# A change to a kernel

A Trainium2 kernel in raw Bass. Each change is traced through the code before it is run; then its result is given, and at the end why.

## The inputs

From the reference program:

~~~python
D_MODEL = 1024
BATCH = 1
SEQ = 512
DEPTH = 1
MEM_LEN = 256
FOX_HEADS = 8
FOX_HEAD_DIM = 64
DSA_HEADS = 8
DSA_HEAD_DIM = 64
IDX_HEADS = 8
IDX_DIM = 64
MEM_HEADS = 4
MEM_HEAD_DIM = 128
BRANCH_WIDTH = 512
N_BRANCHES = 3
D_FF = 2816
ROPE_THETA = 10000.0
Q_BLOCK = 128
TOPK_MAX = 256
EPS = 1e-6
SPLIT_SIZES = (
    BRANCH_WIDTH, BRANCH_WIDTH, BRANCH_WIDTH,
    FOX_HEADS,
    BRANCH_WIDTH, DSA_HEAD_DIM, DSA_HEAD_DIM,
    IDX_HEADS * IDX_DIM, IDX_DIM, IDX_HEADS,
    BRANCH_WIDTH,
    N_BRANCHES * D_MODEL,
)
SPLIT_POINTS = tuple(int(v) for v in np.cumsum(SPLIT_SIZES)[:-1])
D_IN = int(sum(SPLIT_SIZES))
D_MIX = D_MODEL
C_CONV = D_MIX // 2
C_POOL = D_MIX - C_CONV
CONV_HEADS = 8
CONV_WIDTH = 31
POOL_WINDOWS = (2, 4, 8, 16)
N_POOL_GROUPS = len(POOL_WINDOWS)
POOL_GROUP = C_POOL // N_POOL_GROUPS
D_IN_2 = 2 * C_CONV + C_POOL
D_FF_2 = ((8 * D_MODEL // 3 + 255) // 256) * 256
RMS_EPS = 1e-6
LN_EPS = 1e-5
_drawn_inputs = setup_inputs
def setup_inputs(seed=0):
    out = dict(first_inputs(seed))
    for name, value in second_inputs(seed + 1).items():
        if name != "x":
            out[name + "_2"] = value
    return out
def setup_inputs(seed=0):
    import zlib
    import numpy as np
    out = dict(_drawn_inputs(seed))
    spreads = {}
    factors = {'ffn1_norm': 4.72,
     'mix_norm': 4.511,
     'mem_norm': 8.0,
     'fox_q_norm': 8.0,
     'fox_k_norm': 8.0,
     'dsa_q_norm': 8.0,
     'dsa_k_norm': 8.0,
     'mem_q_norm': 8.0,
     'mem_k_norm': 8.0,
     'ffn2_norm': 6.614,
     'b_in_2': 38.186,
     'b_dw_2': 20.163,
     'ln_g_2': 84.683,
     'ln_b_2': 200.0,
     'g_mix_2': 8.0,
     's_pool_2': 8.0,
     'g_ffn_2': 8.0}
    for name, (base, spread) in spreads.items():
        noise = np.random.default_rng([zlib.crc32(name.encode()), seed]).standard_normal(out[name].shape)
        drawn = base * np.exp(spread * noise) if base else spread * noise
        out[name] = __import__('jax').numpy.asarray(drawn.astype(out[name].dtype))
    for name, factor in factors.items():
        out[name] = (out[name] * factor).astype(out[name].dtype)
    return out
~~~

## The kernel

This version passes the check below. Parts that the changes do not touch are left out, as marked.

~~~python
from contextlib import ExitStack
import numpy as np
import concourse.bass as bass
from concourse import mybir
ALU = mybir.AluOpType
ACT = mybir.ActivationFunctionType
F32 = mybir.dt.float32
F32R = mybir.dt.float32r
BF16 = mybir.dt.bfloat16
I32 = mybir.dt.int32
P = 128
D = 1024
S = 512
MEM = 256
# ... lines 15 to 18 left out
HD = 64
MHEADS = 4
FF = 2816
FC = FF // P
QB = S // P
# ... lines 24 to 35 left out
RING = 4
# ... lines 37 to 40 left out
DVE_LOWS = 4
WARM = 7
# ... lines 43 to 48 stand in the diff
U_IN = U_DN1 + N_DN
U_BR = U_IN + N_IN
U_WO = U_BR + N_BR
U_GU2 = U_WO + N_WO
U_DN2 = U_GU2 + N_GU
U_IN2 = U_DN2 + N_DN
U_WO2 = U_IN2 + N_IN2
U_GU3 = U_WO2 + N_WO2
U_DN3 = U_GU3 + N_GU
UNITS = U_DN3 + N_DN
# ... lines 59 to 72 left out
WINDOW_OF = (3, 2, 1, 0)
# ... lines 74 to 82 left out
PAIRS, IDX_PAIRS = len(ITEMS) // 2, N_IDX // 2
TURN_LAG, WEIGH_LAG = 1, 2
# ... lines 85 to 102 left out
def build(nc, T):
    ctx = ExitStack()
    with ctx:
        base = [16512]
        def at(name, shape, dt, offset=None):
            size = int(np.prod(shape[1:])) * 4
            if offset is None:
                offset = base[0]
                base[0] += size + (-size) % 32
            return nc.alloc_sbuf_tensor_at(name, shape, dt, offset=offset)
        raw_at = base[0]
        raw = at("raw_weights", [P, RING, DK * P], F32)
        wl = at("weights_low", [P, RING, DK * P], F32R, raw_at)
        wh = at("weights_high", [P, RING, DK * P], F32R)
        h = at("residual", [P, DK, S], F32)
        x_at = base[0]
        xh = at("input_high", [P, DK, S], F32R)
# ... lines 120 to 128 stand in the diff
        fk = at("fox_k", [P, 4, S], F32, big + 9 * K2)
# ... lines 130 to 135 left out
        tri = at("triangle", [P, S], F32, big + 26 * K2 + 1024)
# ... lines 137 to 151 left out
        wpool = at("pool_weights", [P, 4, P], F32, big + 28 * K2)
# ... lines 153 to 160 left out
        rstd = at("token_factor", [P, S], F32)
# ... lines 162 to 173 left out
        stat = at("softmax_stats", [P, 3, 4], F32)
# ... lines 175 to 180 stand in the diff
        def v(name, c=0):
            o = VEC_COLS[name][0] + c
            return vec[:, o:o + 1]
# ... lines 184 to 189 left out
        mem_in = at("mem_in", [P, DK, MEM], F32, big + 29 * K2)
# ... lines 191 to 201 left out
        bank = [ctx.enter_context(nc.psum_tensor(f"bank{i}", [P, S], F32)) for i in range(8)]
        sems = {}
        def sem(name):
            if name not in sems:
                sems[name] = ctx.enter_context(nc.semaphore(name))
            return sems[name]
        raw_loaded = [sem(f"raw_loaded{i}") for i in range(RING)]
        high_done, low_done, unit_done = sem("high_done"), sem("low_done"), sem("unit_done")
# ... lines 210 to 254 left out
        for c in range(8, 12):
            end = max(p for p in range(IDX_PAIRS, PAIRS) if chunk_id(2 * p) == c) + WEIGH_LAG
# ... lines 257 to 261 left out
        FINAL_ADDS = 1
# ... lines 263 to 268 stand in the diff
            return [g for g in range(GATES) if GATE_STEP[g] + 1 == n]
# ... lines 270 to 327 left out
        def _(pool):
            def low_part(u, i=None):
                pool.wait_ge(high_done, u + 1 if i is None else i * RING + (u + 1))
                pool.tensor_tensor(wl[:, u % RING, :], raw[:, u % RING, :], wh[:, u % RING, :].bitcast(F32),
                                   ALU.subtract).then_inc(low_done, 1)
            def low_parts(first, end):
                start, stop = -(-first // RING), end // RING
                for u in range(first, start * RING):
                    low_part(u)
                with pool.Fori(start, stop) as i:
                    for s in range(RING):
                        low_part(s, i)
                for u in range(stop * RING, end):
                    low_part(u)
            added_up = [0]
            def add_square(total, square):
                pool.tensor_tensor(total, total, square, ALU.add).then_inc(sem("squares_added"), 1)
                added_up[0] += 1
                pool.wait_ge(sem("squares_added"), added_up[0])
            def add_squares(name):
# ... lines 348 to 357 stand in the diff
                low_part(U_IN + j)
# ... lines 359 to 363 left out
                if IN_STEPS[i] in NORM:
                    k, n = upto_step(IN_STEPS, NORM, i), tokens(IN_STEPS[i])
                    pool.wait_ge(sem("in_square_high"), k)
                    pool.tensor_tensor(sq_low[k % 2][:, 0:n], sq_in[k % 2][:, 0:n], sq_high[k % 2][:, 0:n].bitcast(F32),
                                       ALU.subtract).then_inc(sem("in_square_low"), 1)
            for g in range(GATES):
# ... lines 370 to 374 left out
# ... lines 375 to 381 stand in the diff
                pool.tensor_tensor(tiles[8][:, :], first, conv[:, c, :], ALU.add).then_inc(sem("conv_totalled"), 1)
# ... lines 383 to 389 left out
# ... lines 390 to 396 stand in the diff
                pool.wait_ge(sem("out_gained"), m + 1)
                pool.tensor_tensor(out_t[:, m, :], out_t[:, m, :], rstd[:, :], ALU.mult).then_inc(sem("pool_out_ready"), 1)
        @block.tensor
        def _(pe):
# ... lines 401 to 405 left out
            def project(u, out, rh, rl, low_at, n=S, inside=None, behind=None, low=low_done):
                pe.wait_ge(low, low_at)
                for k in range(DK):
                    mm = products(out, u, k, rh[:, k, 0:n], rl[:, k, 0:n], k == 0, k == DK - 1)
                    if k == DK - 1:
                        mm.then_inc(unit_done, 1)
                    if k == behind:
                        inside()
            def spread_unit(u, rh, rl, low_at, first=(), held=(None,)):
                pe.wait_ge(low_done, low_at)
                for m in first or range(DK):
                    if first and m == held[0]:
                        pe.wait_ge(sem(held[1]), held[2])
                    mm = products(bank[m][:, :], u, m, rh, rl, bool(first), False)
                mm.then_inc(unit_done, 1)
            def spread_last(name, u, first, second):
                pe.wait_ge(low_done, u + 2)
                for m in range(DK):
                    mm = products(bank[m][:, :], u, m, *first, False, False)
                    if m == DK - 1:
                        mm.then_inc(unit_done, 1)
                    mm = products(bank[m][:, :], u + 1, m, *second, False, True)
                    mm.then_inc(sem(f"{name}_gathered") if m < DK - 1 else unit_done, 1)
# ... lines 429 to 463 left out
            def gate_up(name, feed, u0):
                pair_start(feed, u0, bank[0][:, :], bank[1][:, :])
                if feed == "ffn1":
                    project(u0 + 2, bank[2][:, :], xh, xl, len(FIRST) + 1, inside=lambda: sums(feed), behind=DK - 1,
                            low=sem("first_low"))
                    project(u0 + 3, bank[3][:, :], xh, xl, len(FIRST) + 2, inside=lambda: spread_factor(feed), behind=2,
                            low=sem("first_low"))
# ... lines 471 to 496 stand in the diff
# ... lines 497 to 543 left out
                        pe.wait_ge(sem("triangle_loaded"), 16)
# ... lines 545 to 560 left out
            pe.wait_ge(sem("zeroed"), 1)
# ... lines 562 to 568 stand in the diff
                    if g < 2:
                        pe.wait_ge(sem("in_taken"), len(IN_STEPS) - 2 * (g == 0))
                    for k in range(DK):
                        for part in range(3):
                            if k == 0 and part == 0:
                                pe.wait_ge(low_done, u + 1)
# ... lines 575 to 705 left out
            for f in range(N_WO - 2):
                pe.wait_ge(sem("merged_low"), f + 1)
                spread_unit(U_WO + f, mgh[:, f, :], mgl[:, f, :], U_WO + f + 1,
                            first=(6, 7, 0, 1, 2, 3, 4, 5) if f == 0 else (), held=(3, "branches_read", DK))
# ... lines 710 to 716 stand in the diff
                if c == 1:
# ... lines 718 to 731 left out
                    pe.wait_ge(sem("pool_weights_loaded"), 16)
# ... lines 733 to 736 left out
                    pe.wait_ge(sem("pool_out"), i - 1)
                pe.matmul(maps[i % 2][:, :], wpool[:, WINDOW_OF[i], :], pooled[i][:, :], start=True, stop=True
                          ).then_inc(sem("pool_mapped"), 1)
# ... lines 740 to 749 left out
                        pe.wait_ge(sem("mixed_low"), DK - k)
                    if m == 4 and k == 7:
                        pe.wait_ge(sem("pool_out"), 4)
# ... lines 753 to 786 left out
            for c in range(2):
                pe.wait_ge(sem("mixed_low"), 4 + c + 1)
                spread_unit(U_WO2 + 4 + c, wo2_high[:, c, :], wo2_low[:, c, :], U_WO2 + 4 + c + 1)
# ... lines 790 to 796 stand in the diff
                    mm = pe.matmul(bank[4][:, b:b + 1], square[:, b * P:(b + 1) * P], ones[:, 0:1],
                                   start=(first and b == 0), stop=(last and b == QB - 1), skip_group_check=True)
# ... lines 799 to 805 stand in the diff
            last_sums(tiles[0], True, False)
# ... lines 807 to 809 left out
            last_sums(tiles[DK - 1], False, True).then_inc(sem("norm_sum"), 1)
# ... lines 811 to 818 left out
        def _(act):
            def high(u, i=None):
                wait, trip = (lambda c: c) if i is None else (lambda c: i * 4 + c), u // RING + 1
                act.wait_ge(raw_loaded[u % RING], 16 * trip if i is None else i * 16 + 16 * trip)
                if u >= RING or i is not None:
                    act.wait_ge(unit_done, wait(u - RING + 1))
                act.copy(wh[:, u % RING, :], raw[:, u % RING, :]).then_inc(high_done, 1)
            def after(u, i=None):
                if u + LEAD < UNITS:
                    high(u + LEAD, i=i)
# ... lines 829 to 836 left out
            def feed_root(name, src, n=QB, count=D, bias=0):
                act.wait_ge(sem("norm_sum"), nth(name))
                act.activation(root[:, 0, 0:n], src[:, 0:n], ACT.Sqrt, bias=eps[:, bias:bias + 1], scale=1.0 / count
                               ).then_inc(sem("norm_root"), 1)
# ... lines 841 to 852 left out
            def stepped():
                n_steps = len(IN_STEPS)
                for j in range(n_steps + FLUSH):
# ... lines 856 to 889 left out
                        act.wait_ge(sem("mem_loaded"), 16)
# ... lines 891 to 899 left out
                    if 0 <= i < n_steps and IN_STEPS[i] in ROPE:
# ... lines 901 to 907 left out
                        for to in range(0, HD if kind in ("dk", "ik") else P, half):
                            of = to + (half if to % HD == 0 else -half)
# ... lines 910 to 914 left out
                    for t, step in ((ki, 0), (kd, IN_STEPS.index("dk"))):
                        if j == step + 4:
# ... lines 917 to 942 stand in the diff
                act.activation(sin[:, :], ang[:, :], ACT.Sin).then_inc(sem("sine"), 1)
# ... lines 944 to 959 stand in the diff
# ... lines 960 to 979 left out
# ... lines 980 to 986 stand in the diff
# ... lines 987 to 1056 left out
            for u in range(U_BR, U_BR + N_BR):
                if u >= U_BR + 2:
                    after(u)
                for m in range(DK):
                    if U_BR + (12 * m + 11) // DK == u:
                        act.wait_ge(sem("merge_summed"), m + 1)
                        act.copy(mgh[:, m, :], tiles[3 + m % 2][:, :]).then_inc(sem("merged_high"), 1)
                        if m + 2 < DK:
                            sigmoids(m + 2)
            for u in range(U_WO, U_GU2 - 1):
# ... lines 1067 to 1073 stand in the diff
                for b in range(STACK // 2, STACK):
# ... lines 1075 to 1082 left out
                act.wait_ge(sem("pool_mapped"), i + 1)
                act.activation(ymix_pool[:, g, :], maps[i % 2][:, :], ACT.Copy, scale=v("s_pool_2", g)
                               ).then_inc(sem("pool_out"), 1)
            def map_high(i):
                g = WINDOW_OF[i]
                act.wait_ge(sem("pool_out"), i + 1)
                act.copy(wo2_high[:, 4 + g, :], ymix_pool[:, g, :]).then_inc(sem("mixed_high"), 1)
# ... lines 1090 to 1122 left out
            for c in range(4):
                act.wait_ge(sem("ln_scaled"), c + 1)
                act.activation(ymix[:, c, :], ymix[:, c, :], ACT.Silu, bias=v("ln_b_2", c)).then_inc(sem("ln_out"), 1)
                act.wait_ge(sem("ln_out"), c + 1)
                act.copy(wo2_high[:, c, :], ymix[:, c, :]).then_inc(sem("mixed_high"), 1)
                if c in (0, 2):
                    after(U_WO2 + 2 + c // 2)
            for u in range(U_WO2 + 4, U_GU3 - 1):
# ... lines 1131 to 1137 stand in the diff
                act.wait_ge(sem("residual_added"), added("final", m))
# ... lines 1139 to 1146 left out
        def _(dve):
            owned = [0]
            def own(ins):
                owned[0] += 1
                ins.then_inc(sem("dve_own"), 1)
                dve.wait_ge(sem("dve_own"), owned[0])
# ... lines 1153 to 1188 left out
            def feed(name, gain, gathered, u_last, share, parts=True, count=DK):
                for m in range(count):
                    if m < DK - 1:
                        dve.wait_ge(sem(f"{gathered}_gathered"), m + 1)
                    else:
                        dve.wait_ge(unit_done, u_last + 1)
# ... lines 1195 to 1197 left out
                    if parts and m:
# ... lines 1199 to 1225 stand in the diff
                    if j - MEM_STEP == 12:
# ... lines 1227 to 1239 left out
                    if 0 <= i < n_steps and IN_STEPS[i] in TURN:
# ... lines 1241 to 1249 left out
                        else:
                            for b in range(QB):
                                ins = dve.tensor_tensor(forget[:, 0, b, :], src[:, b, 0:HEADS],
# ... lines 1253 to 1312 left out
            for m in range(DK):
# ... lines 1314 to 1322 left out
                low("ffn1", "ffn1_norm", m)
# ... lines 1324 to 1330 stand in the diff
# ... lines 1331 to 1337 left out
            for part in TURN_PARTS:
                own(dve.scalar_tensor_tensor(out=ang[:, :], in0=turns[:, :], scalar=-part, in1=ang[:, :],
                                             op0=ALU.mult, op1=ALU.add))
# ... lines 1341 to 1346 stand in the diff
            feed("mix", "mix_norm", "g1", U_IN - 1, 0.5)
# ... lines 1348 to 1413 left out
            for m in range(DK):
# ... lines 1415 to 1419 left out
                for n in range(3):
                    ins = dve.tensor_tensor(tiles[n][:, :], bank[3 * (m % 2) + n][:, :], gate_slot(n * DK + m),
# ... lines 1422 to 1428 left out
                                  ).then_inc(sem("merge_summed"), 1)
# ... lines 1430 to 1436 stand in the diff
                own(dve.tensor_tensor(ident_stack[:, :], ident_stack[:, :], ident[:, s * BLOCK:(s + 1) * BLOCK], ALU.add))
# ... lines 1438 to 1469 left out
            def taps():
                for c, count in DVE_TAPS.items():
                    for k in range(count):
# ... lines 1473 to 1475 left out
                        else:
                            ins = dve.scalar_tensor_tensor(out=conv[:, c, :] if k == count - 1 else total, in0=src,
# ... lines 1478 to 1489 left out
                dve.wait_ge(sem("mixed_high"), i + 1)
                dve.tensor_tensor(wo2_low_pool[:, g, :], ymix_pool[:, g, :], wo2_high[:, 4 + g, :].bitcast(F32), ALU.subtract
                                  ).then_inc(sem("mixed_low"), 1)
# ... lines 1493 to 1541 left out
            for c in range(4):
                dve.wait_ge(sem("mixed_high"), 4 + c + 1)
                dve.tensor_tensor(wo2_low[:, c, :], ymix[:, c, :], wo2_high[:, c, :].bitcast(F32), ALU.subtract
# ... lines 1545 to 1551 stand in the diff
                                         in1=h[:, DK - 1, :], op0=ALU.mult, op1=ALU.add
# ... lines 1553 to 1565 left out
def column_units(w):
    n = w.shape[1] // P
    return w.reshape(DK, P, n, P).transpose(2, 1, 0, 3).reshape(n, P, DK * P)
# ... lines 1569 to 1575 stand in the diff
    pools = np.stack([b[k, m] for k, m in POOL_HALF]).reshape(4, DK, P, P).transpose(0, 2, 1, 3)
# ... lines 1577 to 1591 left out
    order = [x for c in range(4) for x in (c, 4 + c)] + [8 + g for g in WINDOW_OF]
# ... lines 1593 to 1626 left out
    tri = np.ones((P, S), np.float32)
# ... lines 1628 to 1659 left out
~~~

## The check

Each version is built for the chip and then run in the instruction-level simulator with its race detector on. The run must end, and the outputs must be finite and agree with the reference within bounds. A version can fail by a data race, a semaphore race, a deadlock, NaN or inf, wrong values, a read of memory that it has not written, or a refusal by the build. The simulator fills memory that was never written with NaN and refuses most reads of bytes that still belong to an earlier tile.

## Change 1, to the kernel above

~~~diff
--- before.py
+++ after.py
@@ -43,6 +43,10 @@
 IN_STEPS = (["ik"] + ["fq"] * 4 + ["fk"] * 4 + ["iq", "mq", "iq", "dq"] + ["fv", "km", "vm", "dq"] * 3
             + ["fv", "km", "vm", "dk", "mq", "iq", "mq", "mq", "iq"])
 GATES = 3 * DK
+PLAIN = 4
+MIXED = FC - PLAIN
+HALF = S // 2
+D_OF, E_OF, F_OF, G_OF, B21, B22, B11, B12 = range(8)
 N_GU, N_DN, N_IN, N_BR, N_WO, N_IN2, N_WO2 = 2 * FC, FC, len(IN_STEPS) + GATES, 12, 8, 12, 8
 U_GU1 = 0
 U_DN1 = U_GU1 + N_GU
@@ -120,9 +124,18 @@
         xl = at("input_low", [P, DK, S], F32R)
         big = base[0]
         base[0] += 2 * FC * S * 4
-        hh = at("hidden_high", [P, FC, S], F32R, big)
-        hl = at("hidden_low", [P, FC, S], F32R, big + FC * S * 4)
         K2 = S * 4
+        hid_a = at("hidden_first", [P, 12, S], F32, x_at + 4 * K2)
+        hid_b = at("hidden_rest", [P, FC - 12, S], F32, big + 12 * K2)
+        hl_a = at("hidden_low_first", [P, 12, S], F32R, x_at + 4 * K2)
+        hl_b = at("hidden_low_rest", [P, FC - 12, S], F32R, big + 12 * K2)
+        hh_a = at("hidden_high_first", [P, 4, S], F32R, x_at)
+        hh_b = at("hidden_high_mid", [P, 14, S], F32R, big + 22 * K2)
+        hh_c = at("hidden_high_end", [P, 4, S], F32R, big + 39 * K2)
+        xmix = [at(f"input_mixed{k}", [P, 7, S], F32R, big + o * K2) for k, o in enumerate((0, 22, 29, 36))]
+        sums = [at(f"weight_sum{e}", [P, S], F32, big + (7 + e) * K2) for e in range(3)]
+        sum_l = [at(f"weight_sum_low{e}", [P, S], F32R, big + (7 + e) * K2) for e in range(3)]
+        sum_h = [at(f"weight_sum_high{e}", [P, S], F32R, big + o * K2) for e, o in enumerate((10, 11, 43))]
         fq = at("fox_q", [P, 4, S], F32, big)
         kd = at("dsa_k", [P, S], F32, big + 4 * K2)
         fv = at("fox_v", [P, QB, BW], F32, big + 5 * K2)
@@ -175,6 +188,9 @@
         root = at("token_root", [P, 2, QB], F32)
         t_at = base[0]
         tiles = [at(f"tile{i}", [P, S], F32) for i in range(9)]
+        xsum = [at("input_sums0", [P, 8, HALF], F32, big + 12 * K2), at("input_sums1", [P, 8, HALF], F32, t_at + 4 * K2)]
+        work = at("pair_work", [P, 2, 4, HALF], F32, t_at + 2 * K2)
+        sixth = at("pair_sixth", [P, 2, HALF], F32, t_at + 6 * K2)
         ident_h = at("identity_half", [P, P], BF16)
         mask_h = at("causal_mask_half", [P, P], BF16, big + 28 * K2 + 1536)
         assert base[0] <= 229368, base[0]
@@ -263,6 +279,17 @@
         MEM_STEP = 0
         SEARCH0 = HEADS // 2
         FORGET_STEP = 9
+        GAIN = {"ffn1": "ffn1_norm", "ffn2": "ffn2_norm", "ffn3": "g_ffn_2"}
+        def hidden(f):
+            return hid_a[:, f, :] if f < 12 else hid_b[:, f - 12, :]
+        def hidden_low(f):
+            return hl_a[:, f, :] if f < 12 else hl_b[:, f - 12, :]
+        def hidden_high(f):
+            return hh_a[:, f, :] if f < 4 else hh_b[:, f - 4, :] if f < 18 else hh_c[:, f - 18, :]
+        def before(name, count):
+            return ("g1", "g2", "g3").index(name) * count
+        def halves_of(tile):
+            return tile.rearrange("p (a n) -> p a n", n=HALF)
         def gate_unit(g):
             return U_IN + len(IN_STEPS) + g
         def gates_at(n):
@@ -348,10 +375,32 @@
                 for m in range(1, POOL_SQUARES):
                     pool.wait_ge(sem("input_square"), fed(name, m))
                     add_square(tiles[0][:, :], tiles[m][:, :])
+            def mixed_input_low(name, k):
+                pool.wait_ge(sem("mixed_high"), before(name, 4) + k + 1)
+                pool.tensor_tensor(xmix[k][:, :, HALF:], xsum[k % 2][:, 0:7, :], xmix[k][:, :, 0:HALF].bitcast(F32),
+                                   ALU.subtract).then_inc(sem("mixed_low_first"), 1)
+            def gate_up_lows(name, first, u0):
+                for u in range(first, u0 + 2 * PLAIN):
+                    low_part(u)
+                    if u in (u0 + 4, u0 + 5):
+                        mixed_input_low(name, u - u0 - 4)
+                with pool.Fori(0, MIXED // 2) as i:
+                    for c in range(2):
+                        u = u0 + 2 * (PLAIN + c)
+                        for e in range(2):
+                            pool.wait_ge(sem("sum_high"), before(name, 54) + i * 6 + (3 * c + e + 1))
+                            pool.wait_ge(sem("sums"), before(name, 72) + i * 8 + (4 * c + 2 * e + 2))
+                            pool.tensor_tensor(sum_l[e][:, :], sums[e][:, :], sum_h[e][:, :].bitcast(F32), ALU.subtract
+                                               ).then_inc(sem("sum_low"), 1)
+                        pool.wait_ge(high_done, i * 4 + (u + 2))
+                        for s in (u % RING, (u + 1) % RING):
+                            pool.tensor_tensor(wl[:, s, :], raw[:, s, :], wh[:, s, :].bitcast(F32), ALU.subtract
+                                               ).then_inc(low_done, 1)
             pool.wait_ge(sem("first_low"), len(FIRST) + DVE_LOWS - 2)
             pool.sem_inc(low_done, DVE_LOWS)
             pool.wait_ge(sem("squares_totalled"), DK - 1)
-            low_parts(DVE_LOWS, U_IN + 2)
+            gate_up_lows("g1", DVE_LOWS, U_GU1)
+            low_parts(U_DN1, U_IN + 2)
             add_squares("mix")
             pool.wait_ge(sem("squares_totalled"), totalled("mix"))
             for j in range(2, len(IN_STEPS) + 2):
@@ -375,7 +424,8 @@
                 pool.tensor_tensor(gate_slot(g), gate_slot(g), rstd[:, :], ALU.mult).then_inc(sem("gates_scaled"), 1)
             low_parts(U_BR + 3, U_GU2 + 2)
             add_squares("ffn2")
-            low_parts(U_GU2 + 2, U_IN2 + 2)
+            gate_up_lows("g2", U_GU2 + 2, U_GU2)
+            low_parts(U_DN2, U_IN2 + 2)
             add_squares("mix2")
             low_parts(U_IN2 + 2, U_IN2 + 11)
             def conv_total(first, c):
@@ -390,7 +440,8 @@
             conv_total(tiles[8][:, :], 3)
             low_parts(U_IN2 + 12, U_GU3 + 2)
             add_squares("ffn3")
-            low_parts(U_GU3 + 2, UNITS)
+            gate_up_lows("g3", U_GU3 + 2, U_GU3)
+            low_parts(U_DN3, UNITS)
             add_squares("final")
             pool.wait_ge(sem("out_factor"), 1)
             for m in range(POOL_OUT):
@@ -471,26 +522,55 @@
                 else:
                     project(u0 + 2, bank[2][:, :], xh, xl, u0 + 3, inside=lambda: spread_factor(feed), behind=1)
                     project(u0 + 3, bank[3][:, :], xh, xl, u0 + 4)
-                with pe.Fori(1, FC // 2) as i:
+                for c in range(2, PLAIN):
+                    pe.wait_ge(sem("ff_banks"), before(name, FC) + c - 1)
+                    for g in range(2):
+                        u = u0 + 2 * c + g
+                        project(u, bank[2 * (c % 2) + g][:, :], xh, xl, u + 1)
+                pe.wait_ge(sem("mixed_low_first"), before(name, 2) + 2)
+                pe.wait_ge(sem("mixed_low_last"), before(name, 2) + 2)
+                with pe.Fori(0, MIXED // 2) as i:
                     for c in range(2):
-                        pe.wait_ge(sem(f"{name}_banks"), i * 2 + (c - 1))
-                        for g in range(2):
-                            project(u0 + 2 * c + g, bank[2 * c + g][:, :], xh, xl, i * 4 + (u0 + 2 * c + g + 1))
-            def down(name, feed, u0):
-                pe.wait_ge(sem(f"{feed}_factor"), 1)
-                pe.wait_ge(sem(f"{name}_split"), 3)
-                for f in range(2):
-                    spread_unit(u0 + f, hh[:, f, :], hl[:, f, :], u0 + f + 1, first=(4, 5, 6, 7, 0, 1, 2, 3) if f == 0 else (), held=(0, f"{name}_banks", FC))
-                pe.wait_ge(sem(f"{name}_split"), FC)
-                with pe.Fori(0, (FC - 6) // 4) as i:
+                        pe.wait_ge(sem("ff_banks"), before(name, FC) + i * 2 + (c + PLAIN - 1))
+                        mixed_pair(name, i, c, u0 + 2 * (PLAIN + c))
+            def mixed_product(out, high, low, of):
+                for k in range(4):
+                    w = slice(k * P, (k + 1) * P)
+                    pe.matmul(out, high[:, w], xmix[k][:, of, 0:HALF], start=k == 0, stop=False)
+                    pe.matmul(out, low[:, w], xmix[k][:, of, 0:HALF], start=False, stop=False)
+                    mm = pe.matmul(out, high[:, w], xmix[k][:, of, HALF:], start=False, stop=k == 3)
+                return mm
+            def mixed_pair(name, i, c, u):
+                gate, up, b = u % RING, (u + 1) % RING, 4 - 4 * c
+                first, second = slice(0, HALF), slice(HALF, S)
+                pe.wait_ge(sem("sum_low"), before(name, 36) + i * 4 + (2 * c + 1))
+                mixed_product(bank[b + 1][:, first], sum_h[0], sum_l[0], G_OF).then_inc(sem("sums_read"), 1)
+                pe.wait_ge(sem("sum_low"), before(name, 36) + i * 4 + (2 * c + 2))
+                mixed_product(bank[b][:, second], sum_h[1], sum_l[1], E_OF).then_inc(sem("sums_read"), 1)
+                pe.wait_ge(sem("last_sum_low"), before(name, 18) + i * 2 + (c + 1))
+                mixed_product(bank[b + 2][:, second], sum_h[2], sum_l[2], B22).then_inc(sem("sums_read"), 1)
+                pe.wait_ge(low_done, i * 4 + (u + 1))
+                mixed_product(bank[b + 1][:, second], wh[:, gate, 0:S], wl[:, gate, 0:S], D_OF)
+                mixed_product(bank[b + 2][:, first], wh[:, gate, S:2 * S], wl[:, gate, S:2 * S], F_OF).then_inc(unit_done, 1)
+                pe.wait_ge(low_done, i * 4 + (u + 2))
+                mixed_product(bank[b][:, first], wh[:, up, 0:S], wl[:, up, 0:S], B11).then_inc(sem("six"), 1)
+                mixed_product(bank[b + 3][:, first], wh[:, up, S:2 * S], wl[:, up, S:2 * S], B21).then_inc(unit_done, 1)
+            def down(name, u0):
+                pe.wait_ge(sem("ff_banks"), before(name, FC) + FC - 1)
+                for f in range(4):
+                    pe.wait_ge(sem("ff_split"), before(name, FC) + f + 1)
+                    spread_unit(u0 + f, hidden_high(f), hidden_low(f), u0 + f + 1,
+                                first=(4, 5, 6, 7, 0, 1, 2, 3) if f == 0 else (), held=(0, "ff_banks", before(name, FC) + FC))
+                with pe.Fori(0, 2) as i:
                     for c in range(4):
-                        f = bass.ds(i * 4 + (c + 2), 1)
-                        spread_unit(u0 + 2 + c, hh[:, f, :].rearrange("p a n -> p (a n)"),
-                                    hl[:, f, :].rearrange("p a n -> p (a n)"), i * 4 + (u0 + c + 3))
-                pe.wait_ge(sem(f"{name}_split"), FC + 1)
-                for f in range(FC - 4, FC - 2):
-                    spread_unit(u0 + f, hh[:, f, :], hl[:, f, :], u0 + f + 1)
-                spread_last(name, u0 + FC - 2, (hh[:, FC - 2, :], hl[:, FC - 2, :]), (hh[:, FC - 1, :], hl[:, FC - 1, :]))
+                        pe.wait_ge(sem("ff_split"), before(name, FC) + i * 4 + (c + 5))
+                        spread_unit(u0 + 4 + c, hh_b[:, bass.ds(i * 4 + c, 1), :].rearrange("p a n -> p (a n)"),
+                                    hl_a[:, bass.ds(i * 4 + (c + 4), 1), :].rearrange("p a n -> p (a n)"), i * 4 + (u0 + c + 5))
+                for f in range(12, FC - 2):
+                    pe.wait_ge(sem("ff_split"), before(name, FC) + f + 1)
+                    spread_unit(u0 + f, hidden_high(f), hidden_low(f), u0 + f + 1)
+                pe.wait_ge(sem("ff_split"), before(name, FC) + FC)
+                spread_last(name, u0 + FC - 2, *((hidden_high(f), hidden_low(f)) for f in (FC - 2, FC - 1)))
             def late_sums(i):
                 return i == 1 or (0 <= i < len(IN_STEPS) and IN_STEPS[i] == "km")
             def head_sums(i):
@@ -562,7 +642,7 @@
             for _ in range(WARM):
                 pe.matmul(bank[7][:, 0:MEM], km[:, 0, 0:P], km[:, 0, :], start=True, stop=True)
             gate_up("g1", "ffn1", U_GU1)
-            down("g1", "ffn1", U_DN1)
+            down("g1", U_DN1)
             def gate_products():
                 for g in range(GATES):
                     u = gate_unit(g)
@@ -710,7 +790,7 @@
             pe.wait_ge(sem("merged_low"), DK)
             spread_last("wo", U_WO + N_WO - 2, (mgh[:, DK - 2, :], mgl[:, DK - 2, :]), (mgh[:, DK - 1, :], mgl[:, DK - 1, :]))
             gate_up("g2", "ffn2", U_GU2)
-            down("g2", "ffn2", U_DN2)
+            down("g2", U_DN2)
             def conv_taps(c):
                 pe.wait_ge(sem(f"stacked_low{c}"), 16 * STACK * STACK // 2)
                 pe.wait_ge(sem(f"stacked_high{c}"), 16 * STACK * STACK // 2)
@@ -790,7 +870,7 @@
             pe.wait_ge(sem("mixed_low"), DK)
             spread_last("wo2", U_WO2 + 6, (wo2_high[:, 2, :], wo2_low[:, 2, :]), (wo2_high[:, 3, :], wo2_low[:, 3, :]))
             gate_up("g3", "ffn3", U_GU3)
-            down("g3", "ffn3", U_DN3)
+            down("g3", U_DN3)
             pe.wait_ge(sem("residual_added"), added("final", 4))
             def last_sums(square, first, last):
                 for b in range(QB):
@@ -799,7 +879,7 @@
                 return mm
             def keep_warm(n):
                 for _ in range(n):
-                    pe.matmul(bank[0][:, :], wh[:, (UNITS - 1) % RING, 0:P], hh[:, FC - 1, :], start=True, stop=True)
+                    pe.matmul(bank[0][:, :], wh[:, (UNITS - 1) % RING, 0:P], hidden_high(FC - 1), start=True, stop=True)
             pe.wait_ge(sem("residual_added"), added("final", 0))
             keep_warm(3)
             pe.wait_ge(sem("squares_totalled"), totalled("ffn3") + FINAL_ADDS)
@@ -917,26 +997,61 @@
                             act.wait_ge(sem("in_roped"), upto_step(IN_STEPS, ROPE, step))
                             act.dma_start(t[HD:P, :], t[0:HD, :]).then_inc(sem("shared_keys"), 16)
             def gate_up(name, feed_name, u0):
-                def pair(i):
+                def silu(c, at):
+                    act.wait_ge(sem("ff_gate"), before(name, FC) + at)
+                    act.activation(tiles[c][:, :], tiles[c][:, :], ACT.Silu).then_inc(sem("ff_silu"), 1)
+                def mixed_input(k):
+                    act.wait_ge(sem("mixed"), before(name, 4) + k + 1)
+                    act.copy(xmix[k][:, :, 0:HALF], xsum[k % 2][:, 0:7, :]).then_inc(sem("mixed_high"), 1)
+                def take_sixth(c, at):
+                    act.wait_ge(sem("six"), before(name, 18) + at)
+                    act.copy(sixth[:, c, :], bank[4 - 4 * c][:, 0:HALF]).then_inc(sem("sixth_out"), 1)
+                def sum_highs(q, i=None):
+                    def at(n, step):
+                        return n if i is None else i * step + n
+                    u = u0 + 2 * (PLAIN + q)
+                    act.wait_ge(sem("sums"), before(name, 72) + at(4 * q + 1, 8))
+                    act.copy(sum_h[0][:, :], sums[0][:, :]).then_inc(sem("sum_high"), 1)
+                    high(u + 1, i=i)
+                    act.wait_ge(sem("sums"), before(name, 72) + at(4 * q + 2, 8))
+                    act.copy(sum_h[1][:, :], sums[1][:, :]).then_inc(sem("sum_high"), 1)
+                    act.wait_ge(sem("sums"), before(name, 72) + at(4 * q + 3, 8))
+                    high(u, i=i)
+                    act.wait_ge(sem("sums"), before(name, 72) + at(4 * q + 4, 8))
+                    act.copy(sum_h[2][:, :], sums[2][:, :]).then_inc(sem("sum_high"), 1)
+                for c in range(PLAIN):
+                    if c == 2 or (u0 and c < 2):
+                        after(u0 + 2 * c)
+                    if c == 0:
+                        feed_root(feed_name, bank[4])
+                        if u0:
+                            after(u0 + 1)
+                    silu(c % 2, c + 1)
+                    if c == 2 or (u0 and c == 1):
+                        after(u0 + 2 * c + 1)
+                    if c == 0:
+                        mixed_input(0)
+                        mixed_input(1)
+                    elif c < 3:
+                        mixed_input(c + 1)
+                    if c == 2:
+                        sum_highs(0)
+                sum_highs(1)
+                with act.Fori(0, MIXED // 2 - 1) as i:
                     for c in range(2):
-                        if u0 or i is not None:
-                            after(u0 + 2 * c, i)
-                        if c == 0 and i is None:
-                            feed_root(feed_name, bank[4])
-                            if u0:
-                                after(u0 + 1)
-                        one = (0 if i is None else i * 2) + (c + 1)
-                        act.wait_ge(sem(f"{name}_gate"), one)
-                        act.activation(tiles[c][:, :], tiles[c][:, :], ACT.Silu).then_inc(sem(f"{name}_silu"), 1)
-                        if i is not None or (u0 and c):
-                            after(u0 + 2 * c + 1, i)
-                        act.wait_ge(sem(f"{name}_act"), one)
-                        f = bass.ds(i * 2 + c, 1) if i is not None else slice(c, c + 1)
-                        act.copy(hh[:, f, :].rearrange("p a n -> p (a n)"), tiles[2 + c][:, :]
-                                 ).then_inc(sem(f"{name}_high"), 1)
-                pair(None)
-                with act.Fori(1, FC // 2) as i:
-                    pair(i)
+                        take_sixth(c, i * 2 + (c + 1))
+                        silu(c, i * 2 + (PLAIN + c + 1))
+                        sum_highs(c + 2, i)
+                for c in range(2):
+                    take_sixth(c, MIXED - 1 + c)
+                    silu(c, FC - 1 + c)
+                    high(u0 + N_GU + c)
+                    if c == 0:
+                        for f in range(4):
+                            hidden_split(name, f)
+            def hidden_split(name, f):
+                act.wait_ge(sem("ff_hidden"), before(name, FC) + (PLAIN + f + 1 if f < MIXED else f - MIXED + 1))
+                act.copy(hidden_high(f), hidden(f)).then_inc(sem("ff_high"), 1)
             def rotary_tables():
                 act.wait_ge(sem("angles"), 1)
                 act.activation(turns[:, :], ang[:, :], ACT.Abs).then_inc(sem("act_own"), 1)
@@ -944,16 +1059,15 @@
                 act.wait_ge(sem("act_own"), 1)
                 act.activation(cos[:, :], turns[:, :], ACT.Sin, bias=eps[:, 2:3], scale=-1.0
                                ).then_inc(sem("sine"), 1)
-            def down(u0, loads=(), between=None):
-                for f in range(2):
+            def down(name, u0, loads=(), between=None):
+                for f in range(FC - 2):
                     after(u0 + f)
-                if between:
-                    between()
-                with act.Fori(0, (FC - 6) // 4) as i:
-                    for c in range(4):
-                        after(u0 + 2 + c, i)
-                for f in range(FC - 4, FC - 2):
-                    after(u0 + f)
+                    if f == 0:
+                        act.wait_ge(unit_done, u0)
+                    for j in ((2 * f + 4, 2 * f + 5) if f < 2 else (f + 6,) if f + 6 < FC else ()):
+                        hidden_split(name, j)
+                    if f == 1 and between:
+                        between()
                 for dst, src, name in loads:
                     act.dma_start(dst, T[src]).then_inc(sem(name), 16)
                 after(u0 + FC - 2)
@@ -980,7 +1094,7 @@
             high(4)
             high(5)
             gate_up("g1", "ffn1", U_GU1)
-            down(U_DN1, ((mem_in[:, :, :], "mem_t", "mem_loaded"), (tri[:, :], "triangle", "triangle_loaded")),
+            down("g1", U_DN1, ((mem_in[:, :, :], "mem_t", "mem_loaded"), (tri[:, :], "triangle", "triangle_loaded")),
                  rotary_tables)
             feed("mix", "mix_norm", U_IN - 1)
             stepped()
@@ -1067,7 +1181,7 @@
                 after(u)
             feed("ffn2", "ffn2_norm", U_GU2 - 1)
             gate_up("g2", "ffn2", U_GU2)
-            down(U_DN2, ((wpool[:, :, :], "pool_weights", "pool_weights_loaded"),))
+            down("g2", U_DN2, ((wpool[:, :, :], "pool_weights", "pool_weights_loaded"),))
             feed("mix2", "g_mix_2", U_IN2 - 1)
             def stack(c):
                 act.wait_ge(sem("glu_done"), c + 1)
@@ -1131,7 +1245,7 @@
                 after(u)
             feed("ffn3", "g_ffn_2", U_GU3 - 1)
             gate_up("g3", "ffn3", U_GU3)
-            down(U_DN3)
+            down("g3", U_DN3)
             act.activation(root[:, 0, 0:1], eps[:, 0:1], ACT.Sqrt).then_inc(sem("act_own"), 1)
             act.wait_ge(sem("act_own"), 4)
             for m in range(DK):
@@ -1199,27 +1313,103 @@
                         low(name, gain, m - 1)
                 if parts:
                     low(name, gain, DK - 1)
-            def gate_up(name, u0):
-                dve.sem_inc(sem(f"{name}_split"), 1)
-                with dve.Fori(0, FC // 2) as i:
-                    for c in range(2):
-                        one = i * 2 + (c + 1)
-                        dve.wait_ge(unit_done, i * 4 + (u0 + 2 * c + 1))
-                        dve.tensor_tensor(tiles[c][:, :], bank[2 * c][:, :], rstd[:, :], ALU.mult
-                                          ).then_inc(sem(f"{name}_gate"), 1)
-                        dve.wait_ge(unit_done, i * 4 + (u0 + 2 * c + 2))
-                        dve.wait_ge(sem(f"{name}_split"), one)
-                        dve.tensor_tensor(tiles[2 + c][:, :], bank[2 * c + 1][:, :], rstd[:, :], ALU.mult
-                                          ).then_inc(sem(f"{name}_banks"), 1)
-                        dve.wait_ge(sem(f"{name}_silu"), one)
-                        dve.wait_ge(sem(f"{name}_banks"), one)
-                        dve.tensor_tensor(tiles[2 + c][:, :], tiles[2 + c][:, :], tiles[c][:, :], ALU.mult
-                                          ).then_inc(sem(f"{name}_act"), 1)
-                        dve.wait_ge(sem(f"{name}_high"), one)
-                        f = bass.ds(i * 2 + c, 1)
-                        dve.tensor_tensor(hl[:, f, :].rearrange("p a n -> p (a n)"), tiles[2 + c][:, :],
-                                          hh[:, f, :].rearrange("p a n -> p (a n)").bitcast(F32), ALU.subtract
-                                          ).then_inc(sem(f"{name}_split"), 1)
+            def gate_up(name, feed_name, u0):
+                def plain(c):
+                    p = c % 2
+                    dve.wait_ge(unit_done, u0 + 2 * c + 1)
+                    dve.tensor_tensor(tiles[p][:, :], bank[2 * p][:, :], rstd[:, :], ALU.mult
+                                      ).then_inc(sem("ff_gate"), 1)
+                    dve.wait_ge(unit_done, u0 + 2 * c + 2)
+                    dve.tensor_tensor(tiles[2 + p][:, :], bank[2 * p + 1][:, :], rstd[:, :], ALU.mult
+                                      ).then_inc(sem("ff_banks"), 1)
+                    dve.wait_ge(sem("ff_silu"), before(name, FC) + c + 1)
+                    dve.wait_ge(sem("ff_banks"), before(name, FC) + c + 1)
+                    dve.tensor_tensor(hidden(MIXED + c), tiles[2 + p][:, :], tiles[p][:, :], ALU.mult
+                                      ).then_inc(sem("ff_hidden"), 1)
+                def mixed_input(k):
+                    t, gain = xsum[k % 2], GAIN[feed_name]
+                    if k >= 2:
+                        dve.wait_ge(sem("mixed_low_first"), before(name, 2) + k - 1)
+                    own(dve.scalar_tensor_tensor(out=t[:, B11:B12 + 1, :], in0=halves_of(h[:, k, :]), scalar=v(gain, k),
+                                                 in1=halves_of(rstd[:, :]), op0=ALU.mult, op1=ALU.mult))
+                    own(dve.scalar_tensor_tensor(out=t[:, B21:B22 + 1, :], in0=halves_of(h[:, k + 4, :]), scalar=v(gain, k + 4),
+                                                 in1=halves_of(rstd[:, :]), op0=ALU.mult, op1=ALU.mult))
+                    own(dve.tensor_tensor(t[:, D_OF:G_OF + 1:G_OF - D_OF, :], t[:, B12:B12 + 1, :].to_broadcast([P, 2, HALF]),
+                                          t[:, B22:B11 + 1, :], ALU.subtract))
+                    own(dve.tensor_tensor(t[:, E_OF, :], t[:, D_OF, :], t[:, B11, :], ALU.subtract))
+                    dve.tensor_tensor(t[:, F_OF, :], t[:, B21, :], t[:, E_OF, :], ALU.add).then_inc(sem("mixed"), 1)
+                def mixed_input_low(k):
+                    dve.wait_ge(sem("mixed_high"), before(name, 4) + k + 1)
+                    dve.tensor_tensor(xmix[k][:, :, HALF:], xsum[k % 2][:, 0:7, :], xmix[k][:, :, 0:HALF].bitcast(F32),
+                                      ALU.subtract).then_inc(sem("mixed_low_last"), 1)
+                def weight_sums(q, i=None):
+                    def at(n, step):
+                        return n if i is None else i * step + n
+                    u = u0 + 2 * (PLAIN + q)
+                    gate, up = raw[:, u % RING, :], raw[:, (u + 1) % RING, :]
+                    dve.wait_ge(raw_loaded[u % RING], at(16 * (u // RING + 1), 16))
+                    if q:
+                        dve.wait_ge(sem("sums_read"), before(name, 54) + at(3 * q - 2, 6))
+                    dve.tensor_tensor(sums[0][:, :], gate[:, 0:S], gate[:, S:2 * S], ALU.add).then_inc(sem("sums"), 1)
+                    dve.wait_ge(raw_loaded[(u + 1) % RING], at(16 * ((u + 1) // RING + 1), 16))
+                    if q:
+                        dve.wait_ge(sem("sums_read"), before(name, 54) + at(3 * q - 1, 6))
+                    dve.wait_ge(sem("sums"), before(name, 72) + at(4 * q + 1, 8))
+                    dve.tensor_tensor(sums[1][:, :], sums[0][:, :], up[:, 0:S], ALU.add).then_inc(sem("sums"), 1)
+                    dve.tensor_tensor(gate[:, 0:S], gate[:, 0:S], up[:, 0:S], ALU.add).then_inc(sem("sums"), 1)
+                    if q:
+                        dve.wait_ge(sem("sums_read"), before(name, 54) + at(3 * q, 6))
+                    dve.wait_ge(sem("sums"), before(name, 72) + at(4 * q + 2, 8))
+                    dve.tensor_tensor(sums[2][:, :], sums[1][:, :], up[:, S:2 * S], ALU.add).then_inc(sem("sums"), 1)
+                    dve.wait_ge(sem("sum_high"), before(name, 54) + at(3 * q + 3, 6))
+                    dve.tensor_tensor(sum_l[2][:, :], sums[2][:, :], sum_h[2][:, :].bitcast(F32), ALU.subtract
+                                      ).then_inc(sem("last_sum_low"), 1)
+                def combine(p, out, i=None):
+                    def at(n, step):
+                        return n if i is None else i * step + n
+                    c = p % 2
+                    b, w, gate = 4 - 4 * c, work[:, c, :, :], halves_of(tiles[c][:, :])
+                    dve.wait_ge(sem("sixth_out"), before(name, 18) + at(p + 1, 2))
+                    dve.tensor_tensor(w[:, 2, :], sixth[:, c, :], bank[b][:, HALF:S], ALU.add).then_inc(sem("partial"), 1)
+                    dve.wait_ge(sem("partial"), before(name, 36) + at(2 * p + 1, 4))
+                    dve.tensor_tensor(w[:, 1:4:2, :], w[:, 2:3, :].to_broadcast([P, 2, HALF]), halves_of(bank[b + 1][:, :]),
+                                      ALU.subtract).then_inc(sem("partial"), 1)
+                    dve.wait_ge(sem("partial"), before(name, 36) + at(2 * p + 2, 4))
+                    dve.tensor_tensor(gate[:, 0, :], bank[b + 2][:, 0:HALF], w[:, 3, :], ALU.subtract)
+                    dve.tensor_tensor(gate[:, 1, :], bank[b + 1][:, 0:HALF], w[:, 3, :], ALU.subtract
+                                      ).then_inc(sem("ff_gate"), 1)
+                    dve.tensor_tensor(w[:, 1, :], w[:, 1, :], bank[b + 2][:, HALF:S], ALU.add)
+                    dve.wait_ge(unit_done, at(u0 + 2 * (PLAIN + p) + 2, 4))
+                    dve.tensor_tensor(w[:, 0, :], sixth[:, c, :], bank[b + 3][:, 0:HALF], ALU.add).then_inc(sem("ff_banks"), 1)
+                    dve.wait_ge(sem("ff_silu"), before(name, FC) + at(PLAIN + p + 1, 2))
+                    dve.wait_ge(sem("ff_banks"), before(name, FC) + at(PLAIN + p + 1, 2))
+                    dve.tensor_tensor(out, gate, w[:, 0:2, :], ALU.mult).then_inc(sem("ff_hidden"), 1)
+                plain(0)
+                mixed_input(0)
+                mixed_input(1)
+                plain(1)
+                mixed_input(2)
+                mixed_input_low(2)
+                mixed_input(3)
+                plain(2)
+                mixed_input_low(3)
+                weight_sums(0)
+                plain(3)
+                weight_sums(1)
+                for first, end, t in ((0, 6, hid_a), (6, MIXED // 2 - 1, hid_b)):
+                    with dve.Fori(first, end) as i:
+                        for c in range(2):
+                            f = bass.ds(i * 2 + (c - 2 * first), 1)
+                            combine(c, t[:, f, :].rearrange("p a (b n) -> p (a b) n", n=HALF), i)
+                            weight_sums(c + 2, i)
+                combine(MIXED - 2, halves_of(hidden(MIXED - 2)))
+                split_hidden(name, 0, 4)
+                combine(MIXED - 1, halves_of(hidden(MIXED - 1)))
+            def split_hidden(name, first, end):
+                for f in range(first, end):
+                    dve.wait_ge(sem("ff_high"), before(name, FC) + f + 1)
+                    dve.tensor_tensor(hidden_low(f), hidden(f), hidden_high(f).bitcast(F32), ALU.subtract
+                                      ).then_inc(sem("ff_split"), 1)
             def stepped():
                 n_steps = len(IN_STEPS)
                 for j in range(n_steps + FLUSH):
@@ -1324,7 +1514,8 @@
             dve.wait_ge(high_done, 3)
             first_low(2, slice(0, DK * P))
             factor("ffn1")
-            gate_up("g1", U_GU1)
+            gate_up("g1", "ffn1", U_GU1)
+            split_hidden("g1", 4, 8)
             dve.wait_ge(sem("constants_loaded"), 16 * 4)
             dve.tensor_copy(ident_h[:, :], ident[:, :])
             dve.wait_ge(sem("vectors_loaded"), 16)
@@ -1341,6 +1532,7 @@
             dve.tensor_scalar(ang[:, :], ang[:, :], PI_BELOW, -PI_BELOW, ALU.min, ALU.max
                               ).then_inc(sem("angles"), 1)
             dve.wait_ge(sem("sine"), 2)
+            split_hidden("g1", 8, FC)
             for to in range(0, P, HD):
                 half = slice(to, to + HD // 2)
                 dve.tensor_scalar(sin[half, :], sin[half, :], -1.0, None, ALU.mult).then_inc(sem("sine_signed"), 1)
@@ -1430,7 +1622,8 @@
                 merge_low(m)
             feed("ffn2", "ffn2_norm", "wo", U_GU2 - 1, 1.0)
             factor("ffn2")
-            gate_up("g2", U_GU2)
+            gate_up("g2", "ffn2", U_GU2)
+            split_hidden("g2", 4, FC)
             dve.wait_ge(unit_done, U_DN2 + 18)
             own(dve.tensor_tensor(ident_stack[:, :], ident[:, 0:BLOCK], ident[:, BLOCK:2 * BLOCK], ALU.add))
             for s in range(2, STACK):
@@ -1545,7 +1738,8 @@
                                   ).then_inc(sem("mixed_low"), 1)
             feed("ffn3", "g_ffn_2", "wo2", U_GU3 - 1, 1.0)
             factor("ffn3")
-            gate_up("g3", U_GU3)
+            gate_up("g3", "ffn3", U_GU3)
+            split_hidden("g3", 4, FC)
             def last_residual():
                 dve.wait_ge(unit_done, UNITS)
                 dve.scalar_tensor_tensor(out=h[:, DK - 1, :], in0=bank[DK - 1][:, :], scalar=1.0,
@@ -1569,7 +1763,8 @@
 def row_units(w):
     return w.reshape(-1, P, D)
 def gate_up_units(gate, up):
-    g, u = column_units(gate), column_units(up)
+    order = [*range(MIXED, FC), *range(MIXED)]
+    g, u = column_units(gate)[order], column_units(up)[order]
     return np.stack([g, u], axis=1).reshape(-1, P, DK * P)
 def mixed_units(w):
     b = w.reshape(DK, P, DK, P).transpose(0, 2, 1, 3)
~~~

### Trace

1. Hunks in order.
- Constants PLAIN=4, MIXED=18, HALF=256 and seven indices.
- Buffers: hh/hl are replaced by hid_a/b, hl_a/b, hh_a/b/c, xmix, sums, sum_l, sum_h. These overlay x_at and big.
- xsum, work and sixth overlay big and tiles.
- Helpers: GAIN, hidden*, before, halves_of.
- Pool: gate_up_lows, using mixed_high, sum_high, sums, sum_low, mixed_low_first, low_done.
- PE: plain pairs, then seven mixed products per pair over banks 0-7; new down; keep_warm operand.
- ACT: silu, mixed_input (incs mixed_high), sum_highs, take_sixth, hidden_split, new down.
- DVE: plain, mixed_input, weight_sums, combine, split_hidden. Host: the weight pairs are reordered.

2. Space. K2 = 2048 bytes. The region at big holds 2*22 = 44 K2. xmix takes 0-7, 22-29, 29-36, 36-43; sums 7-10; sum_h 10, 11, 43; hid_b 12-22. All fit. hid_a ends at x_at+16 K2, which is big. xsum[1] takes tiles 4-7, work (2*4*256 floats = 4 K2) tiles 2-5, sixth tile 6. base[0] does not grow.

3. Do overlays collide in time? The plain results are hidden(18..21) = hid_b[6..9], big+18..22, clear of xsum[0] at big+12..16. hid_a overlays xh and xl, and `combine` first waits `sixth_out`, which follows `six` from PE, issued after the plain projections; the Trainium skill says matmuls start and complete in program order. hh_b overlays xmix, and ACT takes `act.wait_ge(unit_done, u0)` before split 4. Those three orders hold.

4. Weight sums, trip q=0: sums[0] (count 1), sums[1] (2), the in-place gate sum (3), sums[2] (4). Pool overwrites sums[0] after count 2 (`2 * e + 2`) and sums[1] after 4, so DVE's reads of them are done. ACT calls `high(u + 1)` before the gate is altered (up is unaltered throughout) and `high(u, i=i)` after count 3. q=1 waits sums_read 1, 2, 3, the releases of q=0; middle q=8 (i=3, c=0, local q=2) waits 22, 23, 24, equal to 3*7+1..3. The last, q=17, comes from i=7, c=1.

5. Banks. Pair 0 uses 4-7 and waits ff_banks 3; pair 1 uses 0-3 and waits 4, after plain(3). Pair 2 waits 5, after combine(0)'s last bank read. Within bank b+1 the first-half group is complete before the second half starts, so clearing bits over the bank leaves its data intact. ACT reads bank b after `six`, when PE moves to b+3; DVE reads bank b only after sixth_out. combine's reads of b+1 and b+2 also follow `six`, and that of b+3 follows unit_done.

6. Could gate_up deadlock? For g1, plain 2 needs units 4-7. ACT has high(4), high(5) and then `after` at c == 2. high(u0+9) needs unit_done u0+6, met by plain pair 2. DVE reaches weight_sums(0) after mixed_input_low(3), which needs the fourth mixed_high; ACT issues mixed_input(3) before sum_highs(0). No cycle appears. combine runs p = 0..11, 12..15, then 16 and 17, giving 18 ff_hidden plus 4 plain, equal to FC.

7. down: ACT splits 0-3 in gate_up, then f=0 gives 4, 5; f=1 gives 6, 7; f=2 gives 8; f=15 gives 21. The counts match DVE's `ff_high` waits and PE's `ff_split` waits. PE's Fori(0, 2) covers f = 4..11: hh_b 0..7, hl_a 4..11.

8. Are the new semaphore names fresh? `sem(name)` returns the same object for the same string. The new ACT line is `act.copy(xmix[k][:, :, 0:HALF], xsum[k % 2][:, 0:7, :]).then_inc(sem("mixed_high"), 1)`. The kept ACT code of the second mixer has `act.copy(wo2_high[:, 4 + g, :], ymix_pool[:, g, :]).then_inc(sem("mixed_high"), 1)`, and `act.copy(wo2_high[:, c, :], ymix[:, c, :]).then_inc(sem("mixed_high"), 1)`. It is one semaphore. The new low counters, mixed_low_first and mixed_low_last, avoid the old mixed_low; the high one does not avoid its namesake.

9. Counts. g1 adds 4, so 4; g2 adds 4, so 8. Both use before() of 0 and 4, correct until here. Next comes the wo2 stage, whose DVE waits are unchanged: `dve.wait_ge(sem("mixed_high"), i + 1)`, thresholds 1..4, and `dve.wait_ge(sem("mixed_high"), 4 + c + 1)`, thresholds 5..8. With 8 already present, all eight pass without any copy of this stage. No printed line rebases them, and no hunk touches them.

10. Does anything else order the DVE read after the copy? For the pool part, ACT's copy waits pool_out i+1, then writes wo2_high. DVE's subtraction reads `wo2_high[:, 4 + g, :]`, with only the mixed_high wait printed directly before it. Lines before that wait are left out. For the conv part the print is whole between loop head and subtraction: `for c in range(4):`, the mixed_high wait, then `wo2_low[:, c, :], ymix[:, c, :], wo2_high[:, c, :]`. ACT meanwhile waits ln_scaled, runs Silu over ymix[:, c], waits ln_out, and copies to wo2_high. DVE's own ln_scaled work precedes, but the Silu and the copy that follow it on ACT are unordered against the DVE read. For c=3 nothing printed makes DVE wait for Silu at all. The engines run independently, so the reads of ymix and wo2_high race with ACT's writes.

11. Then PE gets mixed_low early and multiplies those lows. g3 is damaged also: before is 8, but the count on entry is 16, so its waits 9..12 pass at once. DVE's mixed_input_low then reads xmix before ACT's copies.

12. Which class? Every mixed_high increment is by ACT in queue order, so each threshold is met by one definite increment, only the wrong stage's: not a semaphore race. What the detector meets is a pair of unordered accesses. Wrong values or stale contents would be a consequence; a wait already satisfied does not hang.

13. Forecast: g1 and g2 appear ordered, the collision of `mixed_high` removes the ordering ACT to DVE in the wo2 stage, and a data race on wo2_high/ymix should be reported first, with g3's xmix behind it.

Verdict before the run: it fails with a data race (chance of passing: 4 in 100).

### Result

The version failed with a data race.

~~~text
RaceCondition: Single-core race (core 0)
READ(mixed_pool_99) without proper synchronization with prior op WRITE(mixed_pool_99) which is Activation instruction #1051, but this READ is only synchronized with Activation instructions through #1050.
Prior Instruction I-9845 : ACT Activation wait:S[pool_mapped]>=1 out=[dt.float32@mixed_pool_99_set+1536:[[2048, 128], [1, 512]]] in=[dt.float32@bank5_set:[[512, 128], [1, 512]], 0, dt.float32@vectors_105_set+255:[[321, 128], [1, 1]], 0] func=ActivationFunctionType.Copy  update:S[pool_out]++1
Current Instruction I-12662 : DVE TensorTensor wait:S[mixed_high]>=1 out=[dt.float32r@wo2_low_pool_96_set+1536:[[2048, 128], [1, 512]]] in=[dt.float32@mixed_pool_99_set+1536:[[2048, 128], [1, 512]], dt.float32@wo2_high_95_set+3584:[[4096, 128], [1, 512]]] op=AluOpType.subtract  update:S[mixed_low]++1
~~~

## Trying a fix

Steps 8 to 10 found this fault. The DVE subtraction I-12662 waits for `mixed_high` >= 1, which g1 had already satisfied, so its read of `mixed_pool_99` at +1536 (group 3) is not ordered after I-9845, Activation #1051. The feed-forward stages need their own counter.

~~~diff
--- before.py
+++ after.py
@@ -377,5 +377,5 @@
                     add_square(tiles[0][:, :], tiles[m][:, :])
             def mixed_input_low(name, k):
-                pool.wait_ge(sem("mixed_high"), before(name, 4) + k + 1)
+                pool.wait_ge(sem("mixed_input_high"), before(name, 4) + k + 1)
                 pool.tensor_tensor(xmix[k][:, :, HALF:], xsum[k % 2][:, 0:7, :], xmix[k][:, :, 0:HALF].bitcast(F32),
                                    ALU.subtract).then_inc(sem("mixed_low_first"), 1)
@@ -1003,5 +1003,5 @@
                 def mixed_input(k):
                     act.wait_ge(sem("mixed"), before(name, 4) + k + 1)
-                    act.copy(xmix[k][:, :, 0:HALF], xsum[k % 2][:, 0:7, :]).then_inc(sem("mixed_high"), 1)
+                    act.copy(xmix[k][:, :, 0:HALF], xsum[k % 2][:, 0:7, :]).then_inc(sem("mixed_input_high"), 1)
                 def take_sixth(c, at):
                     act.wait_ge(sem("six"), before(name, 18) + at)
@@ -1340,5 +1340,5 @@
                     dve.tensor_tensor(t[:, F_OF, :], t[:, B21, :], t[:, E_OF, :], ALU.add).then_inc(sem("mixed"), 1)
                 def mixed_input_low(k):
-                    dve.wait_ge(sem("mixed_high"), before(name, 4) + k + 1)
+                    dve.wait_ge(sem("mixed_input_high"), before(name, 4) + k + 1)
                     dve.tensor_tensor(xmix[k][:, :, HALF:], xsum[k % 2][:, 0:7, :], xmix[k][:, :, 0:HALF].bitcast(F32),
                                       ALU.subtract).then_inc(sem("mixed_low_last"), 1)
~~~

`mixed_high` again counts only the 8 copies to `wo2_high`, matching thresholds 1 to 8. The new counter grows by 4 per feed-forward stage, so `before` gives 0, 4 and 8 correctly, g3 included. One more semaphore is allocated, while the change dropped 18 names of the form `{name}_gate`, so the semaphore limit seems safe. The larger risk is a fault in g3 or the final stage, where left-out overlays were not yet checked. Chance of passing: 84 in 100.

The patched version passed the check.

The pass confirms that a separate counter for the feed-forward inputs is enough in the simulator; the patched version was not run on a chip. The patch cures the fault and gives up no part of the change and no overlap it was entitled to. All three printed feed-forward uses of the name were renamed together, so no hunk is proven alone. The forecast's worry about left-out overlays did not show. The 18 dropped names are six suffixes over three stages, and `{name}_gate` alone gives three of them; the printed hunks of the change also add 17 names, which the try did not count.

## Why change 1 failed

The deciding rule comes from the code: a count wait orders a read after a write only if the count cannot be reached before that write is done, and `sem(name)` returns one object per string, so another stage's increments can reach it. Before the change, the mixer's own copies were the only printed increments, so count 1 implied that ACT had passed `pool_out`. A chip could be harmed too: the Trainium skill's architecture page says engines run in parallel and synchronize only through semaphores.

The trace in hindsight. Steps 8 and 9 decided it, and they hold.

Step 13 is false in its place: "a data race on wo2_high/ymix should be reported first". The message names `mixed_pool`, that is `ymix_pool`, in the pool part at i = 0. Step 10 did not name that operand and treated the pool part as resting on left-out lines.

Step 1 is false in a count: it says "seven indices", and the line that ends in `range(8)` names eight. This is harmless.

Step 6 is false in a clause: "plain 2 needs units 4-7". It needs units 4 and 5, and plain 3 needs 6 and 7.

Step 4 is false in a clause: "before the gate is altered". `high(u + 1)` follows only sums count 1, and DVE can reach count 3 first. This is harmless, as that copy reads the up unit.

Step 11's second fault, g3 entering at 16 against waits 9..12, is gone from the patched version by the same rename. Apart from the false clauses in steps 4 and 6, its pass also supports steps 2 to 7 in the simulator.

To carry over. When a change to a raw kernel adds increments under a semaphore name looked up by string, search the kept code for that name; then either give the new increments a name of their own, or recompute every absolute threshold waited on it after them.
